# A change to a kernel

A Trainium2 kernel in Tile. Each change is traced through the code before it is run; then its result is given, and at the end why.

## The inputs

From the reference program:

~~~python
D_MODEL = 1024
BATCH = 1
SEQ = 1024
DEPTH = 1
EPS = 1e-6
DN_HEADS = 8
DN_DK = 128
DN_DV = 128
DN_QK_WIDTH = DN_HEADS * DN_DK
DN_WIDTH = DN_HEADS * DN_DV
CONV_K = 4
CHUNK = 64
DIL_CONFIGS = ((128, 1), (512, 4), (2048, 16))
HEADS_PER_GROUP = 4
ATTN_HEADS = HEADS_PER_GROUP * len(DIL_CONFIGS)
ATTN_HEAD_DIM = 64
ATTN_WIDTH = ATTN_HEADS * ATTN_HEAD_DIM
ATTN_BLOCK = 128
IN_SPLITS = (DN_QK_WIDTH, DN_QK_WIDTH, DN_WIDTH, DN_WIDTH, DN_HEADS, DN_HEADS,
             ATTN_WIDTH, ATTN_WIDTH, ATTN_WIDTH, ATTN_WIDTH, D_MODEL, D_MODEL)
N_IN = sum(IN_SPLITS)
kernel_name = "hybrid_gated_deltanet_dilated_attn_block"
_drawn_inputs = setup_inputs
def setup_inputs(seed: int = 0) -> dict:
    key = jax.random.key(seed)
    ks = jax.random.split(key, 16)
    f32 = jnp.float32
    d = D_MODEL
    x = jax.random.normal(ks[0], (BATCH, SEQ, d), f32)
    c = jax.random.normal(ks[1], (BATCH, d), f32)
    norm_w = 1.0 + 0.02 * jax.random.normal(ks[2], (DEPTH, d), f32)
    ada_w = jax.random.normal(ks[3], (DEPTH, d, 3 * d), f32) * d ** -0.5
    ada_b = 0.01 * jax.random.normal(ks[4], (DEPTH, 3 * d), f32)
    w_in = jax.random.normal(ks[5], (DEPTH, d, N_IN), f32) * d ** -0.5
    conv_w = jax.random.normal(ks[6], (DEPTH, CONV_K, 2 * DN_QK_WIDTH + DN_WIDTH), f32) * CONV_K ** -0.5
    a_log = jnp.log(jax.random.uniform(ks[7], (DEPTH, DN_HEADS), f32, 1.0, 16.0))
    dt = jnp.exp(jax.random.uniform(ks[8], (DEPTH, DN_HEADS), f32, np.log(1e-3), np.log(1e-1)))
    dt_bias = dt + jnp.log(-jnp.expm1(-dt))
    dn_norm_w = 1.0 + 0.02 * jax.random.normal(ks[9], (DEPTH, DN_DV), f32)
    w_proj_a = jax.random.normal(ks[10], (DEPTH, DN_WIDTH, d), f32) * DN_WIDTH ** -0.5
    w_proj_b = jax.random.normal(ks[11], (DEPTH, ATTN_WIDTH, d), f32) * ATTN_WIDTH ** -0.5
    w_out = jax.random.normal(ks[12], (DEPTH, d, d), f32) * d ** -0.5
    final_norm_w = 1.0 + 0.02 * jax.random.normal(ks[13], (d,), f32)
    return {"x": x, "c": c, "norm_w": norm_w, "ada_w": ada_w, "ada_b": ada_b, "w_in": w_in,
            "conv_w": conv_w, "a_log": a_log, "dt_bias": dt_bias, "dn_norm_w": dn_norm_w,
            "w_proj_a": w_proj_a, "w_proj_b": w_proj_b, "w_out": w_out, "final_norm_w": final_norm_w}
def setup_inputs(seed=0):
    import zlib
    import numpy as np
    out = dict(_drawn_inputs(seed))
    spreads = {}
    factors = {'norm_w': 6.119, 'ada_b': 7.57, 'dn_norm_w': 22.413, 'final_norm_w': 7.445}
    for name, (base, spread) in spreads.items():
        noise = np.random.default_rng([zlib.crc32(name.encode()), seed]).standard_normal(out[name].shape)
        drawn = base * np.exp(spread * noise) if base else spread * noise
        out[name] = __import__('jax').numpy.asarray(drawn.astype(out[name].dtype))
    for name, factor in factors.items():
        out[name] = (out[name] * factor).astype(out[name].dtype)
    return out
~~~

## The kernel

This version passes the check below. Parts that the changes do not touch are left out, as marked.

~~~python
from contextlib import ExitStack
import concourse.bass as bass
import concourse.tile as tile
from concourse import mybir
from concourse._compat import with_exitstack
F32 = mybir.dt.float32
F32R = mybir.dt.float32r
AF = mybir.ActivationFunctionType
OP = mybir.AluOpType
AX = mybir.AxisListType
PSUM = bass.MemoryType.PSUM
DRAM = bass.MemoryType.DRAM
P = 128
T = 1024
D = 1024
H = 8
EPS = 1e-6
BIG = 1e30
LOADS = "s x0 s x1 s x2 s x3 x4 x5 x6 x7 a0 w00 w10 a1 a2 a3 w01 a4 a5 a6 a7 w11"
LAG = 2
FIRST = 2
INFLIGHT = 4
NBIG = 34
ORDER = ("q0 B0 v0 q1 z0 g v1 g z1 g g B1", "k0 k1 q0 v0 z0 g q1 v1 g z1 g B2", "k0 k1 q0 v0 z0 g q1 v1 g z1 g g",
         "k0 k1 q0 v0 z0 g q1 v1 g z1 g g")
NW = 8
TABLE = {AF.Silu: "silu", AF.Exp: "exp", AF.Tanh: "exp", AF.Sigmoid: "sigmoid", AF.Ln: "ln"}
def _free(ap):
    n = 1
    for s in list(ap.shape)[1:]:
        n *= s
    return n
class Event:
    def __init__(self):
        self.t = None
class Slots:
    def __init__(self, sched, pool, tag, n, shape):
        self.s, self.pool, self.tag, self.n, self.shape = sched, pool, tag, n, shape
        self.free_at = [0.0] * n
        self.count = 0
        self.debt = 0
    def get(self, dtype=F32, shape=None, add=None, owed=0):
        while len(self.free_at) <= (0 if add is None else self.debt + add):
            yield lambda: len(self.free_at) > (0 if add is None else self.debt + add)
        self.debt += (add or 0) - owed
        self.free_at.sort()
        t = self.free_at.pop(0)
        if t > self.s.now():
            yield t
        self.count += 1
        return self.pool.tile(shape or self.shape, dtype, tag=self.tag, name=f"{self.tag}{self.count}")
    def put(self, n=1, t=None):
        for _ in range(n):
            self.free_at.append(self.s.cur_last() if t is None else t)
class Stream:
    def __init__(self, gen, prio, name):
        self.gen, self.prio, self.name = gen, prio, name
        self.time = 0.0
        self.last = 0.0
        self.done = {}
        self.block = None
class Engine:
    def __init__(self, sched, eng, name):
        self._s, self._e, self._n = sched, eng, name
    def __getattr__(self, op):
        f = getattr(self._e, op)
        def call(*a, **k):
            r = f(*a, **k)
            self._s.book(self._n, op, k.get("out", a[0] if a else None), a, k)
            return r
        return call
class Sched:
    def __init__(self, nc):
        self.clk = dict(pe=600.0, act=600.0, dve=600.0, pool=600.0, dma=600.0)
        self.streams = []
        self.cur = None
        self.pe = Engine(self, nc.tensor, "pe")
        self.act = Engine(self, nc.scalar, "act")
        self.dve = Engine(self, nc.vector, "dve")
        self.pool = Engine(self, nc.gpsimd, "pool")
        self.sp = Engine(self, nc.sync, "dma")
        self.table = None
    def now(self):
        return self.clk["pe"]
    def cur_last(self):
        return max(self.cur.last, self.now()) if self.cur else self.now()
# ... lines 87 to 137 left out
    def chain(self, e, n=1):
        self.clk[e] += 125 * n
        self.cur.done[e] += 125 * n
        self.cur.last = max(self.cur.last, self.cur.done[e])
    def add(self, gen, prio, name=""):
        s = Stream(gen, prio, name)
        s.time = self.now()
        self.streams.append(s)
        self.streams.sort(key=lambda q: q.prio)
        return s
    def set(self, ev):
        ev.t = self.cur_last()
    def ready(self, s):
        b = s.block
        if b is None:
            return s.time
        if isinstance(b, Slots):
            return s.time if b.free_at else None
        if callable(b):
            return s.time if b() else None
        for e in b:
            if e.t is None:
                return None
        return max([s.time] + [e.t for e in b])
    def step(self, s):
        self.cur = s
        s.last = self.now()
        s.done = {}
        s.block = None
        try:
            w = next(s.gen)
        except StopIteration:
            self.streams.remove(s)
            self.cur = None
            return
        if w is None:
            s.time = s.last
        elif isinstance(w, (int, float)):
            s.time = w
        else:
            s.time = self.now()
            s.block = [w] if isinstance(w, Event) else w
        self.cur = None
# ... lines 181 to 207 left out
def hybrid_block_kernel(ctx: ExitStack, tc: tile.TileContext, x, c, norm_w, ada_w, ada_b, w_tiles, w_vb0, w_vb1,
                        w_vb2, conv_w, a_log, dt_bias, dn_norm_w, w_pa, w_pb, w_out, final_norm_w, consts, out):
    nc = tc.nc
    S = Sched(nc)
    pe, act, dve, pool, sp = S.pe, S.act, S.dve, S.pool, S.sp
    cp = ctx.enter_context(tc.tile_pool(name="const", bufs=1))
    bigp = ctx.enter_context(tc.tile_pool(name="big", bufs=NBIG))
    wrp = ctx.enter_context(tc.tile_pool(name="wr", bufs=2))
    whp = ctx.enter_context(tc.tile_pool(name="wh", bufs=NW - 2))
    midp = ctx.enter_context(tc.tile_pool(name="mid", bufs=6))
    smp = ctx.enter_context(tc.tile_pool(name="small", bufs=6))
    pjp = ctx.enter_context(tc.tile_pool(name="pj", bufs=2, space=PSUM))
    sbp = ctx.enter_context(tc.tile_pool(name="sb", bufs=4, space=PSUM))
    dp = ctx.enter_context(tc.tile_pool(name="dram", bufs=1, space=DRAM))
    ctx.enter_context(tc.manual_schedule())
    big = Slots(S, bigp, "big", NBIG, [P, T])
# ... lines 224 to 229 left out
    def const(shape, name, dtype=F32):
        return cp.tile(shape, dtype, name=name)
# ... lines 232 to 237 left out
    cw = const([P, 24, 4], "cw")
    dnw = const([P, 1], "dnw")
    one_row = const([1, P], "one_row")
    alog = const([P, 8], "alog")
# ... lines 242 to 248 left out
    gsm = const([P, 8, 64], "gsm")
    beta, gg, egc, negegc, dec, gl, g_lo32, tmp64 = (gsm[:, i] for i in range(8))
    s_all = const([P, 64], "s_all")
    ds_all = const([P, 64], "ds_all")
    TT = [const([P, 8, P], f"TT{i}") for i in range(2)]
    Xb = [const([P, 8, 64], f"Xb{i}") for i in range(2)]
    st_a = [const([P, 8, 4, 2], f"sta{g}") for g in range(3)]
    fg_a = [const([P, 4, 8], f"fga{g}") for g in range(3)]
    bet_d = [dp.tile([64, T], F32, name=f"nd{i}") for i in range(4)]
    xd_d = [dp.tile([64, T], F32, name=f"xd{i}") for i in range(4)]
    vb_d = [dp.tile([P, 2048], F32, name=f"vbd{g}") for g in range(3)]
    ya_d = [dp.tile([P, T], F32, name=f"yad{h}") for h in range(H)]
    gate_d = [dp.tile([P, T], F32, name=f"gd{j}") for j in range(16)]
    row_d = dp.tile([1, T], F32, name="rowd")
    fg_d = [dp.tile([32, P], F32, name=f"fgd{g}") for g in range(3)]
    g_d = dp.tile([64, P], F32, name="grow")
    ot_d = [dp.tile([P, T], F32, name=f"otd{h}") for h in range(H)]
    vt_d = [dp.tile([P, T], F32, name=f"vtd{h}") for h in range(H)]
    kt_d = [dp.tile([P, T], F32, name=f"ktd{h}") for h in range(H)]
    st_d = dp.tile([T, 3, 8], F32, name="std")
# ... lines 269 to 279 left out
    def bcast_rows(ap1d, n):
        return bass.AP(tensor=ap1d.tensor, offset=ap1d.offset, ap=[[0, P], [1, n]])
# ... lines 282 to 306 left out
    def restart():
        S.cur.done, S.cur.last = {}, S.now()
    def load_x(a, b):
        for i in range(a, b):
            xs[i] = yield from big.get()
            restart()
            sp.dma_start(xs[i], x[i * P:(i + 1) * P, :])
            S.set(ev_x[i])
    def w_half(i, q):
        u = units[i]
        restart()
        sp.dma_start(u.raw[:, q * 512:q * 512 + 512], u.src[:, q * 512:q * 512 + 512])
        S.set(u.half_raw[q])
    aw = {}
    ev_aw = [Event() for _ in range(16)]
    def ada_fetch(kk):
        for j in (8 + kk, kk):
            aw[j] = yield from big.get()
            restart()
            sp.dma_start(aw[j], ada_w[j * P:(j + 1) * P, :])
            S.set(ev_aw[j])
    def load_late():
        yield ev_h[3][1]
        sp.dma_start(cst[:, 128:1056], consts[:, 128:1056])
        sp.dma_start(cw, conv_w)
        sp.dma_start(alog, bcast_rows(a_log, 8))
        sp.dma_start(dtb, bcast_rows(dt_bias, 8))
        sp.dma_start(dnw, dn_norm_w)
        yield
        S.set(ev_dma_small)
    def consts_start():
        dve.memset(pw[:, 0], -0.5)
        dve.memset(pw[:, 1], 0.5)
        for i in range(2):
            pool.memset(TT[i], 0.0)
            pool.memset(Xb[i], 0.0)
        dve.memset(one_row, 1.0)
        yield ev_row
        for hf in range(2):
            pb = yield from sb.get()
            pe.matmul(pb, one_row, scb[1][0:1, hf * 512:(hf + 1) * 512], start=True, stop=True)
            yield
            if hf == 0:
# ... lines 350 to 354 left out
    def ln_start():
        junk = yield from big.get()
        live = [8]
        def one(i):
# ... lines 359 to 362 left out
            yield
            pool.tensor_tensor(rstd0[:, s_], rstd0[:, s_], pw[:, 0, 0:1], op=OP.pow)
            yield
            dve.tensor_scalar(xs[i], xs[i], rstd0[:, s_], None, op0=OP.mult)
# ... lines 367 to 378 left out
    def ada_dot(j, aw):
        mdt = yield from big.get()
        dve.scalar_tensor_tensor(mdt, aw, 1.0, scb[0], op0=OP.mult, op1=OP.mult, accum_out=mod[:, j:j + 1])
        dve.tensor_tensor(mod[:, j:j + 1], mod[:, j:j + 1], adab[:, j:j + 1], op=OP.add)
        big.put()
# ... lines 384 to 407 left out
    def h_stream():
        while todo_h:
# ... lines 410 to 427 left out
            sb.put()
            pool.tensor_tensor(lo[:, sl], h32, hi[:, sl].bitcast(F32), op=OP.subtract)
            mid.put()
            S.set(ev_h[kk][hf])
# ... lines 432 to 438 left out
    units = []
    def w_unit(src, n, free_k=None):
        u = W()
        u.src, u.n, u.ev, u.raw_ev = src, n, Event(), Event()
        units.append(u)
        return u
    def w_load():
        yield ev_loaded
        for u in units[FIRST:]:
            u.raw = yield from wr.get(shape=[P, u.n])
            sp.dma_start(u.raw, u.src)
            S.set(u.raw_ev)
            yield S.now()
    def w_split():
        yield lambda: hasattr(units[FIRST - 1], "half_raw")
        for u in units[0:FIRST]:
            u.pool = big if u is units[2] else wh
            u.hi = yield from u.pool.get(F32R, shape=[P, u.n])
            u.lo = yield from u.pool.get(F32R, shape=[P, u.n])
        for q in range(2):
            for u in units[0:FIRST]:
# ... lines 460 to 477 left out
    def three(pt, whi, wlo, khi, klo, first, last):
        for w, m, a, z in ((whi, khi, first, False), (whi, klo, False, False), (wlo, khi, False, last)):
            for hf in range(2):
                sl = slice(hf * 512, hf * 512 + 512)
                pe.matmul(pt[:, sl], w, m[:, sl], start=a, stop=z)
            yield S.now()
    KT, QT, VT, ZT = {}, {}, {}, {}
# ... lines 485 to 488 left out
    QB, KB, VB, ZB = {}, {}, {}, {}
# ... lines 490 to 518 left out
    def silu_out(pt, store, i, ev):
        act.activation(store[i], pt, AF.Silu)
        pj.put()
        S.set(ev)
        return
        yield
    def perm(ap, g):
        if g == 0:
            return ap
        r = 4 if g == 1 else 8
        return ap.rearrange("p (u r) -> p r u", r=r)
    def qk_out(pt, store, i, scale, ev):
        g = i // 2
        dst = store[i]
        if g:
            r = 4 if g == 1 else 8
            dst = dst.rearrange("p (r u) -> p r u", r=r)
        act.activation(dst, perm(pt, g), AF.Copy, scale=scale)
        pj.put()
        S.set(ev)
        return
        yield
    def gate_out(pt, j):
        t = GT[j]
        act.activation(t, pt, AF.Tanh, scale=0.5)
        pj.put()
        yield
        sp.dma_start(gate_d[j], t)
        S.set(ev_gate[j])
        big.put()
    GT = {}
    prog = []
    def feat(kind, idx):
        base = dict(qA=0, kA=8, vA=16, zA=24, qB=32, kB=38, zB=44, gA=50, gB=58)[kind]
        u = w_unit(w_tiles[base + idx], T)
        prog.append((kind, idx, u))
    def vtile(g):
        src = (w_vb0, w_vb1, w_vb2)[g]
        n = 272 if g == 0 else 256
        us = []
        for k0, k1 in ((0, 3), (3, 6), (6, 8)):
            us.append(w_unit(src[:, k0 * n:k1 * n], (k1 - k0) * n))
        prog.append(("vB", g, us))
    gates = [("gA", i) for i in range(8)] + [("gB", i) for i in range(8)]
    def gate_tile():
        if gates:
            feat(*gates.pop(0))
# ... lines 566 to 583 left out
    def finish(kind, idx, pt):
        if kind == "kA":
            return conv(pt, 8 + idx, KT, idx, ev_k[idx])
        if kind == "qA":
            return conv(pt, idx, QT, idx, ev_q[idx])
# ... lines 589 to 599 left out
    def out_store(kind, idx):
        st = dict(kA=KT, qA=QT, vA=VT, zA=ZT, qB=QB, kB=KB, zB=ZB, gA=GT, gB=GT)[kind]
        i = idx + 8 if kind == "gB" else idx
        add = dict(kA=4 - idx % 2, qA=1, qB=(4, 0, 4, 0, 4, 0)[idx % 6]).get(kind, 0)
        st[i] = yield from big.get(add=add)
    def v_cols(g, i):
        if g == 0:
            return lambda t: t[:, i * P:(i + 1) * P]
        if g == 1:
            r, ub = divmod(i, 2)
            return lambda t: t.rearrange("p (u r) -> p r u", r=4)[:, r, ub * P:(ub + 1) * P]
        return lambda t: t.rearrange("p (u r) -> p r u", r=8)[:, i, :]
    def v_evac(pt, g, i2, last):
        vt = VB[g]
        n = 272 if g == 0 else 256
        src = pt.rearrange("p (a b) -> p a b", a=2)
        dst = vt[i2 // 2].rearrange("p (a b) -> p a b", a=4)
        a0 = (i2 % 2) * 2
        act.activation(dst[:, a0:a0 + 2, :], src[:, :, 0:256], AF.Copy)
        if g == 0:
            dve.tensor_copy(ba[:, 2 * i2:2 * i2 + 2, :], src[:, :, 256:272])
        pj.put()
        if last:
# ... lines 623 to 630 left out
    def projections():
# ... lines 632 to 658 left out
        def first_end(q):
            kind, idx, u = prog[q]
            yield part[q]
            u.pool.put(2)
            yield from finish(kind, idx, pts[q])
        for q in range(FIRST):
            for hf in range(2):
                S.add(first(q, hf), 2.1 + 0.01 * (2 * q + hf), f"proj{q}{hf}")
            S.add(first_end(q), 2.2, f"{prog[q][0]}{prog[q][1]}")
        yield [e for q in range(FIRST) for e in part[q]]
        for n, (kind, idx, u) in enumerate(prog):
            if n < FIRST:
                continue
            lastp = n == len(prog) - 1
            if kind == "vB":
                w = 272 if idx == 0 else 256
                VB[idx] = []
                for _ in range(2):
                    t = yield from big.get(add=0)
                    VB[idx].append(t)
                for i2 in range(4):
                    pt = yield from pj.get()
                    for kk in range(8):
                        uu = u[kk // 3]
                        if i2 == 0:
                            yield uu.ev
                        c0 = (kk % 3) * w
                        hi, lo = hT[kk]
                        for i in (2 * i2, 2 * i2 + 1):
                            cols = v_cols(idx, i)
                            o = pt[:, (i % 2) * 512:(i % 2) * 512 + w]
                            pe.matmul(o, cols(hi), uu.hi[:, c0:c0 + w], start=kk == 0, stop=False)
                            pe.matmul(o, cols(hi), uu.lo[:, c0:c0 + w], start=False, stop=False)
                            pe.matmul(o, cols(lo), uu.hi[:, c0:c0 + w], start=False, stop=kk == 7)
                        if i2 == 3 and kk in (2, 5, 7):
                            wh.put(2)
                        yield S.now()
                    S.add(v_evac(pt, idx, i2, i2 == 3), 10, f"vB{idx}{i2}")
                continue
            yield from out_store(kind, idx)
            if lastp:
                S.set(ev_tail)
            pt = yield from pj.get()
            yield u.ev
            for kk in range(8):
                yield from three(pt, u.hi[:, kk * P:(kk + 1) * P], u.lo[:, kk * P:(kk + 1) * P], *hT[kk], kk == 0, kk == 7)
                if lastp:
                    big.put(2)
            wh.put(2)
            S.add(finish(kind, idx, pt), 10, f"{kind}{idx}")
        yield from tail_products()
    def stats_stream():
        yield ev_ba
        yield ev_dma_small
        v = "p i h -> p h i"
        bi = ba.rearrange("p i n -> p n i")
        b3 = beta.rearrange("p (h i) -> p h i", h=8)
        g3 = gg.rearrange("p (h i) -> p h i", h=8)
        t3 = tmp64.rearrange("p (h i) -> p h i", h=8)
        l3 = g_lo32.rearrange("p (h i) -> p h i", h=8)
        act.activation(b3, bi[:, 0:8, :], AF.Sigmoid)
        dve.tensor_tensor(g3, bi[:, 8:16, :], dtb[:, :, None].to_broadcast([P, 8, 8]), op=OP.add)
        act.activation(t3, g3, AF.Abs)
        act.activation(t3, t3, AF.Exp, scale=-1.0)
        act.activation(t3, t3, AF.Ln, bias=1.0)
        act.activation(alog, alog, AF.Exp)
        dve.scalar_tensor_tensor(g3, g3, 0.0, t3, op0=OP.max, op1=OP.add)
        dve.scalar_tensor_tensor(g3, g3, -1.0, alog[:, :, None].to_broadcast([P, 8, 8]), op0=OP.mult, op1=OP.mult)
        yield
        pb = yield from sb.get()
        pe.transpose(pb[0:64, 0:P], gg, ident)
        yield
        gt = yield from sq.get()
        act.activation(gt[0:64, :], pb[0:64, 0:P], AF.Copy)
        sb.put()
        yield
        sp.dma_start(g_d, gt[0:64, :])
        sq.put()
        S.set(ev_g)
        pb = yield from sb.get()
        pe.matmul(pb[:, 0:64], upper, gg, start=True, stop=True)
        pe.matmul(pb[:, 64:128], later, gg, start=True, stop=True)
        pe.matmul(pb[:, 128:192], ones, gg, start=True, stop=True)
        yield
        act.activation(egc, pb[:, 0:64], AF.Exp)
        act.activation(dec, pb[:, 64:128], AF.Exp)
        act.activation(gl, pb[:, 128:192], AF.Exp)
        sb.put()
        dve.tensor_scalar(negegc, egc, -1.0, None, op0=OP.mult)
        S.set(ev_stats)
    ev_stats = Event()
    ev_dma_small = Event()
    DT, KP, NT, AT, VR = {}, {}, {}, {}, {}
    ev_n = [Event() for _ in range(H)]
    ev_kp = [Event() for _ in range(H)]
    ev_ik = [Event() for _ in range(H)]
    ev_d = [Event() for _ in range(H)]
    ev_s = [Event() for _ in range(H)]
    ev_T = [Event() for _ in range(H)]
    ev_vr = [Event() for _ in range(H)]
    ev_A = [Event() for _ in range(H)]
    ev_xd = [Event() for _ in range(4)]
    ev_ya = [Event() for _ in range(H)]
    ev_o = [Event() for _ in range(H)]
    ev_ttfree = [Event() for _ in range(H)]
    kss = const([P, H, 8], "kss")
    qss = const([P, H, 8], "qss")
    qpart = const([P, 2, 32], "qpart")
    kpart = const([P, 2, 32], "kpart")
    ik = const([P, H, 8], "ik")
    mo = const([P, H, 8], "mo")
    junk2 = const([P, P], "junk2")
    ev_g = Event()
    g_rows = g_d.rearrange("(h i) p -> h (i p)", h=8)
    def d_stream(h):
        yield [ev_g, ev_stats]
        if h >= 2:
            yield ev_n[h - 2]
        yield lambda: h in KT
        d = yield from big.get(owed=1)
        sp.dma_start(d, g_rows[h:h + 1, :].to_broadcast([P, T]))
        yield
        for i in range(8):
            sl = slice(i * P, (i + 1) * P)
            dve.tensor_tensor_scan(d[:, sl], d[:, sl], strict, 0.0, op0=OP.add, op1=OP.mult)
        yield
        act.activation(d, d, AF.Exp)
        yield
        d3 = d.rearrange("p (a b) -> p a b", a=8)
        pool.tensor_tensor(d3, d3, upper[:, None, :].to_broadcast([P, 8, P]), op=OP.mult)
        DT[h] = d
        S.set(ev_d[h])
    def feature_sums(src, part, dst):
        for hf in range(2):
            s2 = yield from mid.get()
            act.activation(s2, src[:, hf * 512:hf * 512 + 512], AF.Square)
            yield
            s3 = yield from mid.get()
            dve.transpose(s3, s2)
            S.chain("dve")
            dve.tensor_reduce(part[:, 16 * hf:16 * hf + 16], s3.rearrange("p (j d) -> p j d", d=32), AX.X, OP.add)
            mid.put(2)
            yield
        pb = yield from sb.get()
        for m in range(4):
            pe.matmul(pb[32 * m:32 * m + 32, 0:8], fold, part[:, m:32:4], start=True, stop=True)
        yield
        act.activation(dst, pb[:, 0:8], AF.Copy)
        sb.put()
    def k_stream(h):
        yield ev_k[h]
        yield ev_dma_small
        hs = slice(h * 8, h * 8 + 8)
        yield from feature_sums(KT[h], kpart[:, h % 2], kss[:, h])
        yield
        yield ev_stats
        t = ik[:, h]
        dve.tensor_scalar(t, kss[:, h], EPS, None, op0=OP.add)
        dve.reciprocal(s_all[:, hs], t)
        dve.tensor_tensor(s_all[:, hs], s_all[:, hs], beta[:, hs], op=OP.mult)
        dve.tensor_tensor(ds_all[:, hs], s_all[:, hs], dec[:, hs], op=OP.mult)
        S.chain("dve", 3)
        S.set(ev_s[h])
        yield
        pool.tensor_tensor(t, t, pw[:, 1], op=OP.pow)
        S.set(ev_ik[h])
    def kp_stream(h):
        yield ev_k[h]
        kp = yield from big.get(owed=1)
        yield from turn(KT[h], kp, kt_d[h])
        yield ev_s[h]
        kp3 = kp.rearrange("p (a b) -> p a b", a=8)
        pool.tensor_tensor(kp3, kp3, ds_all[:, h * 8:h * 8 + 8, None].to_broadcast([P, 8, P]), op=OP.mult)
        KP[h] = kp
        S.set(ev_kp[h])
    def n_stream(h):
        yield [ev_d[h], ev_s[h]]
        kt, d = KT[h], DT[h]
        n = yield from big.get(owed=1)
        for hf in range(2):
            pb = yield from sb.get()
            for i in range(4):
                sl = slice((4 * hf + i) * P, (4 * hf + i + 1) * P)
                pe.matmul(pb[:, i * P:(i + 1) * P], kt[:, sl], kt[:, sl], start=True, stop=True)
            yield
            for i in range(4):
                ci = 4 * hf + i
                sl = slice(ci * P, (ci + 1) * P)
                dve.scalar_tensor_tensor(n[:, sl], pb[:, i * P:(i + 1) * P], s_all[:, h * 8 + ci:h * 8 + ci + 1],
                                         d[:, sl], op0=OP.mult, op1=OP.mult)
            sb.put()
        n3 = n.rearrange("p (c f) -> p c f", c=8)
        nv = bet_d[h // 2].rearrange("(h c b) (e f) -> h b e c f", h=2, c=8, b=4, e=32)
        yield
        for b in range(4):
            sp.dma_start(nv[h % 2, b], n3[32 * b:32 * b + 32, :, 32 * b:32 * b + 32])
        NT[h] = n
        S.set(ev_n[h])
    def inv_stream(p):
        yield [ev_n[2 * p], ev_n[2 * p + 1]]
        xx = yield from big.get(owed=1)
        tm = yield from mid.get()
        xv = xx[0:64, :]
        sp.dma_start(xv, bet_d[p])
        yield
        pool.memset(xv[:, 0:T:33], 1.0)
        x3 = xv.rearrange("p (k l) -> p k l", k=32)
        for j in range(31):
            a, w = 31 - j, j + 1
            tv = tm[0:64, 0:a * w].rearrange("p (k l) -> p k l", k=a)
            dve.tensor_tensor(tv, x3[:, j, j + 1:, None].to_broadcast([64, a, w]),
                              x3[:, j:j + 1, 0:w].to_broadcast([64, a, w]), op=OP.mult)
            S.chain("dve")
            dve.tensor_tensor(x3[:, j + 1:, 0:w], x3[:, j + 1:, 0:w], tv, op=OP.subtract)
            S.chain("dve")
            if j % 3 == 2:
                yield
        mid.put()
        pool.affine_select(xv.rearrange("p (k l) -> p k l", k=32), xv.rearrange("p (k l) -> p k l", k=32),
                           pattern=[[1, 32], [-1, 32]], compare_op=OP.is_ge, fill=0.0, base=0, channel_multiplier=0)
        yield
        sp.dma_start(xd_d[p], xv)
        big.put()
        S.set(ev_xd[p])
    def merge_stream(h):
        yield ev_xd[h // 2]
        if h >= 2:
            yield ev_ttfree[h - 2]
        i = h % 2
        tt, xb, n = TT[i], Xb[i], NT[h]
        n3 = n.rearrange("p (c f) -> p c f", c=8)
        xv = xd_d[h // 2].rearrange("(h c b) (k l) -> h b k c l", h=2, c=8, b=4, k=32)
        for b in range(4):
            off = 32 if b == 1 else 0
            sp.dma_start(xb[32 * b:32 * b + 32, :, off:off + 32], xv[i, b])
        yield
        for b in range(4):
            off = 32 if b == 1 else 0
            r = slice(32 * b, 32 * b + 32)
            dve.transpose(tt[r, :, 32 * b:32 * b + 32], xb[r, :, off:off + 32])
        yield
        pb = yield from sb.get()
        for b0, b1 in ((0, 1), (2, 3)):
            r0, r1 = slice(32 * b0, 32 * b0 + 32), slice(32 * b1, 32 * b1 + 32)
            for c_ in range(8):
                pe.matmul(pb[r1, c_ * 32:c_ * 32 + 32], n3[r0, c_, r1], xb[r0, c_, 0:32], start=True, stop=True)
        yield
        pn = yield from mid.get()
        act.activation(pn[32:64, 0:256], pb[32:64, 0:256], AF.Copy, scale=-1.0)
        act.activation(pn[96:128, 0:256], pb[96:128, 0:256], AF.Copy, scale=-1.0)
        sb.put()
        yield
        pb = yield from sb.get()
        for b0, b1 in ((0, 1), (2, 3)):
            r0, r1 = slice(32 * b0, 32 * b0 + 32), slice(32 * b1, 32 * b1 + 32)
            for c_ in range(8):
                cs = slice(c_ * 32, c_ * 32 + 32)
                pe.matmul(pb[r0, cs], pn[r1, cs], tt[r1, c_, r1], start=True, stop=True)
                if b0 == 0:
                    pe.matmul(pb[r1, cs], tt[r1, c_, r1], pn[r1, cs], start=True, stop=True)
        yield
        pv = pb.rearrange("p (c f) -> p c f", f=32)
        act.activation(tt[0:32, :, 32:64], pv[0:32, 0:8, :], AF.Copy)
        act.activation(tt[64:96, :, 96:128], pv[64:96, 0:8, :], AF.Copy)
        dve.tensor_copy(xb[32:64, :, 0:32], pv[32:64, 0:8, :])
        sb.put()
        mid.put()
        yield
        pb = yield from sb.get()
        lo, up = slice(0, 64), slice(64, 128)
        for c_ in range(8):
            cs = slice(c_ * 64, c_ * 64 + 64)
            pe.matmul(pb[up, cs], n3[lo, c_, up], xb[lo, c_, :], start=True, stop=True)
        yield
        pn = yield from mid.get()
        act.activation(pn[up, :], pb[up, :], AF.Copy, scale=-1.0)
        sb.put()
        yield
        pb = yield from sb.get()
        for c_ in range(8):
            cs = slice(c_ * 64, c_ * 64 + 64)
            pe.matmul(pb[lo, cs], pn[up, cs], tt[up, c_, up], start=True, stop=True)
        yield
        dve.tensor_copy(tt[lo, :, up], pb[lo, :].rearrange("p (c f) -> p c f", f=64))
        sb.put()
        mid.put()
        big.put()
        S.set(ev_T[h])
    def q_stream(h):
        yield ev_q[h]
        yield ev_n[h]
        kt, qt, d = KT[h], QT[h], DT[h]
        for hf in range(2):
            pb = yield from sb.get()
            for i in range(4):
                sl = slice((4 * hf + i) * P, (4 * hf + i + 1) * P)
                pe.matmul(pb[:, i * P:(i + 1) * P], kt[:, sl], qt[:, sl], start=True, stop=True)
            yield
            for i in range(4):
                ci = 4 * hf + i
                sl = slice(ci * P, (ci + 1) * P)
                dve.scalar_tensor_tensor(d[:, sl], pb[:, i * P:(i + 1) * P], s_all[:, h * 8 + ci:h * 8 + ci + 1],
                                         d[:, sl], op0=OP.mult, op1=OP.mult)
            sb.put()
        AT[h] = d
        S.set(ev_A[h])
    def qsum_stream(h):
        yield ev_q[h]
        yield ev_dma_small
        yield from feature_sums(QT[h], qpart[:, h % 2], qss[:, h])
    def turn(src, dst, bounce):
        t = yield from big.get()
        dve.transpose(t, src)
        yield
        sp.dma_start(bounce, t)
        big.put()
        yield
        bv = bounce.rearrange("(b r) (i j d) -> j r i b d", b=4, i=8, j=4)
        for j in range(4):
            sp.dma_start(dst[32 * j:32 * j + 32, :].rearrange("r (i b d) -> r i b d", i=8, b=4), bv[j])
        yield
    def v_stream(h):
        yield ev_v[h]
        yield ev_ik[h]
        vr = VT[h]
        yield from turn(vr, vr, vt_d[h])
        v3 = vr.rearrange("p (a b) -> p a b", a=8)
        dve.tensor_tensor(v3, v3, ik[:, h, :, None].to_broadcast([P, 8, P]), op=OP.mult)
        VR[h] = vr
        S.set(ev_vr[h])
    def rec_stream(h):
        yield [ev_vr[h], ev_A[h], ev_T[h], ev_kp[h]]
        kt, qt, kp, vr, at, tt = KT[h], QT[h], KP[h], VR[h], AT[h], TT[h % 2]
        o = yield from big.get(owed=1)
        st = None
        for c_ in range(8):
            i = h * 8 + c_
            sl = slice(c_ * P, (c_ + 1) * P)
            if c_:
                pb = yield from sb.get()
                pe.matmul(pb[:, 0:P], kt[:, sl], st, start=True, stop=True)
                pe.matmul(pb[:, P:2 * P], qt[:, sl], st, start=True, stop=True)
                yield
                r = yield from sq.get()
                dve.scalar_tensor_tensor(r, pb[:, 0:P], negegc[:, i:i + 1], vr[:, sl], op0=OP.mult, op1=OP.add)
                act.activation(o[:, sl], pb[:, P:2 * P], AF.Copy, scale=egc[:, i:i + 1])
                sb.put()
                yield
                rr = r
            else:
                rr = vr[:, sl]
            pb = yield from sb.get()
            pe.matmul(pb[:, 0:P], tt[:, c_, :], rr, start=True, stop=True)
            yield
            w = yield from sq.get()
            act.activation(w, pb[:, 0:P], AF.Copy)
            sb.put()
            if c_:
                sq.put()
            yield
            pb = yield from sb.get()
            if c_ < 7:
                pe.matmul(pb[:, 0:P], kp[:, sl], w, start=True, stop=True)
            pe.matmul(pb[:, P:2 * P], at[:, sl], w, start=True, stop=True)
            yield
            if c_ < 7:
                sn = yield from sq.get()
                if c_:
                    dve.scalar_tensor_tensor(sn, st, gl[:, i:i + 1], pb[:, 0:P], op0=OP.mult, op1=OP.add)
                    sq.put()
                else:
                    dve.tensor_copy(sn, pb[:, 0:P])
                st = sn
            if c_:
                dve.tensor_tensor(o[:, sl], pb[:, P:2 * P], o[:, sl], op=OP.add)
            else:
                dve.tensor_copy(o[:, sl], pb[:, P:2 * P])
            sb.put()
            sq.put()
            yield
            act.activation(junk2, o[:, sl], AF.Square, accum_out=mo[:, h, c_:c_ + 1])
            if c_ == 7:
                sq.put()
                yield
        S.set(ev_ttfree[h])
        big.put(5)
        q8, m8 = qss[:, h], mo[:, h]
        dve.tensor_scalar(q8, q8, EPS, P * EPS, op0=OP.add, op1=OP.mult)
        dve.scalar_tensor_tensor(m8, m8, 1.0 / P, q8, op0=OP.mult, op1=OP.add)
        yield
        pool.tensor_tensor(m8, m8, pw[:, 0], op=OP.pow)
        o3 = o.rearrange("p (a b) -> p a b", a=8)
        pool.tensor_tensor(o3, o3, m8[:, :, None].to_broadcast([P, 8, P]), op=OP.mult)
        yield
        yield from turn(o, o, ot_d[h])
        yield ev_z[h]
        z = ZT[h]
        dve.scalar_tensor_tensor(z, o, dnw, z, op0=OP.mult, op1=OP.mult)
        big.put()
        yield
        sp.dma_start(ya_d[h], z)
        big.put()
        S.set(ev_ya[h])
    OG = {}
    ev_og = [Event() for _ in range(3)]
    pend = [0, 0, 0]
    def attn_unit(g, i2, ti):
        qt, kt = QB[2 * g + ti], KB[2 * g + ti]
        tiles = []
        for i in (2 * i2, 2 * i2 + 1):
            prev = (g == 0 and i > 0) or (g == 1 and i % 2 == 1)
            tiles.append((i, i % 2, (i - 1) * P if prev else i * P, 256 if prev else 128))
        pbs = []
        for hd in range(2):
            pb = yield from sb.get()
            pbs.append(pb)
        for i, a, k0, nk in tiles:
            for hd in range(2):
                r = slice(64 * hd, 64 * hd + 64)
                pe.matmul(pbs[hd][:, a * 256:a * 256 + nk], qt[r, i * P:(i + 1) * P], kt[r, k0:k0 + nk], start=True,
                          stop=True)
        yield
        sms = []
        for hd in range(2):
            h4 = 2 * ti + hd
            sm = yield from mid.get()
            sms.append(sm)
            for i, a, k0, nk in tiles:
                msk = amask2 if g == 2 else amask if nk == 256 else amask[:, P:2 * P]
                dve.tensor_tensor_reduce(sm[:, a * 256:a * 256 + nk], pbs[hd][:, a * 256:a * 256 + nk], msk, 1.0, 3e38,
                                         op0=OP.add, op1=OP.min, accum_out=st_a[g][:, i, h4, 0:1])
            sb.put()
            yield
            for i, a, k0, nk in tiles:
                s_ = sm[:, a * 256:a * 256 + nk]
                act.activation(s_, s_, AF.Exp, bias=st_a[g][:, i, h4, 0:1], scale=-1.0,
                               accum_out=st_a[g][:, i, h4, 1:2])
        yield
        pts = []
        for hd in range(2):
            pb = yield from sb.get()
            n = 0
            for i, a, k0, nk in tiles:
                for b in range(nk // P):
                    pe.transpose(pb[:, n * P:(n + 1) * P], sms[hd][:, a * 256 + b * P:a * 256 + (b + 1) * P], ident)
                    n += 1
            yield
            mid.put()
            pt = yield from mid.get()
            act.activation(pt[:, 0:n * P], pb[:, 0:n * P], AF.Copy)
            sb.put()
            pts.append(pt)
        yield
        pb = yield from sb.get()
        n = 0
        for i, a, k0, nk in tiles:
            nb = nk // P
            for b in range(nb):
                ki = k0 // P + b
                for hd in range(2):
                    h4 = 2 * ti + hd
                    vv = VB[g][ki // 4].rearrange("p (a f) -> p a f", a=4)[:, ki % 4, h4 * 64:h4 * 64 + 64]
                    pe.matmul(pb[64 * hd:64 * hd + 64, a * P:(a + 1) * P], vv, pts[hd][:, n * P:(n + 1) * P],
                              start=b == 0, stop=b == nb - 1)
                n += 1
        yield
        dve.tensor_copy(OG[g][ti][:, 2 * i2 * P:2 * (i2 + 1) * P], pb[:, 0:2 * P])
        sb.put()
        mid.put(2)
        pend[g] += 1
        if pend[g] == 8:
            S.set(ev_og[g])
    def attn_group(g):
        yield [ev_vbd[g], ev_qb[2 * g]]
        VB[g] = []
        for q in range(2):
            t = yield from big.get(owed=1)
            sp.dma_start(t, vb_d[g][:, q * T:(q + 1) * T])
            VB[g].append(t)
        S.set(ev_vb[g])
        yield [ev_vb[g], ev_qb[2 * g], ev_qb[2 * g + 1], ev_kb[2 * g], ev_kb[2 * g + 1]]
        if g:
            yield ev_og[g - 1]
        OG[g] = []
        for q in range(2):
            t = yield from big.get(owed=1)
            OG[g].append(t)
        todo = [(i, ti) for i in range(4) for ti in range(2)]
        live = [0]
        def worker():
            while todo:
                i, ti = todo.pop(0)
                yield from attn_unit(g, i, ti)
            live[0] -= 1
        for q in range(2):
            live[0] += 1
            S.add(worker(), 6, f"attn{g}w{q}")
        yield ev_og[g]
        yield lambda: live[0] == 0
        big.put(6)
        sg = st_a[g]
        if g == 0:
            sp.dma_start(st_d.rearrange("(i p) g n -> p i g n", p=P)[:, :, 0], sg.rearrange("p i h s -> p i (h s)"))
        elif g == 1:
            dv = st_d.rearrange("(b p r) g n -> r p b g n", r=4, b=2)
            s4 = sg.rearrange("p (r b) h s -> p r b (h s)", b=2)
            for r in range(4):
                sp.dma_start(dv[r, :, :, 1], s4[:, r])
        else:
            sp.dma_start(st_d.rearrange("(p i) g n -> p i g n", p=P)[:, :, 2], sg.rearrange("p i h s -> p i (h s)"))
        S.set(ev_sg[g])
    ev_sg = [Event() for _ in range(3)]
    ev_yb = [Event() for _ in range(6)]
    def combine(g):
        yield ev_sg
        yield ev_yas[7]
        scr = yield from mid.get()
        sa = scr[:, 0:192].rearrange("p (i n) -> p i n", i=8)
        zt = scr[:, 192:288].rearrange("p (i g h) -> p i g h", i=8, g=3)
        zu = scr[:, 288:320].rearrange("p (i h) -> p i h", i=8)
        fg = fg_a[g]
        fi = fg.rearrange("p h i -> p i h")
        if g == 0:
            sp.dma_start(sa, st_d.rearrange("(i p) g n -> p i (g n)", p=P))
        elif g == 1:
            sv = st_d.rearrange("(b p r) g n -> r p b (g n)", r=4, b=2)
            s4 = sa.rearrange("p (r b) n -> p r b n", b=2)
            for r in range(4):
                sp.dma_start(s4[:, r], sv[r])
        else:
            sp.dma_start(sa, st_d.rearrange("(p i) g n -> p i (g n)", p=P))
        yield
        s5 = sa.rearrange("p i (g h s) -> p i g h s", g=3, s=2)
        dve.tensor_tensor(zu, s5[:, :, 0, :, 0], s5[:, :, 1, :, 0], op=OP.min)
        dve.tensor_tensor(zu, zu, s5[:, :, 2, :, 0], op=OP.min)
        for q in range(3):
            dve.tensor_tensor(zt[:, :, q], zu, s5[:, :, q, :, 0], op=OP.subtract)
        S.chain("dve", 3)
        yield
        act.activation(zt, zt, AF.Exp)
        yield
        for q in range(3):
            dst = zu if q == 0 else fi
            dve.tensor_tensor(dst, zt[:, :, q], s5[:, :, q, :, 1], op=OP.mult)
            if q:
                dve.tensor_tensor(zu, zu, fi, op=OP.add)
        dve.reciprocal(zu, zu)
        dve.tensor_tensor(fi, zt[:, :, g], zu, op=OP.mult)
        S.chain("dve", 7)
        yield
        pb = yield from sb.get()
        pe.transpose(pb[0:32, 0:P], fg.rearrange("p h i -> p (h i)"), ident)
        yield
        act.activation(scr[0:32, 320:320 + P], pb[0:32, 0:P], AF.Copy)
        sb.put()
        yield
        sp.dma_start(fg_d[g], scr[0:32, 320:320 + P])
        mid.put()
        yield
        rows4 = fg_d[g].rearrange("(h i) p -> h (i p)", h=4)
        for ti in range(2):
            og = OG[g][ti]
            for q in range(2):
                sl = slice(q * 512, q * 512 + 512)
                fx = yield from mid.get()
                for hd in range(2):
                    sp.dma_start(fx[64 * hd:64 * hd + 64, :],
                                 rows4[2 * ti + hd:2 * ti + hd + 1, sl].to_broadcast([64, 512]))
                yield
                dve.tensor_tensor(og[:, sl], fx, og[:, sl], op=OP.mult)
                mid.put()
            S.add(apply_gate(g, ti), 7.6, f"apply{g}{ti}")
    def apply_gate(g, ti):
        yield ev_zb[2 * g + ti]
        z, og = ZB[2 * g + ti], OG[g][ti]
        if g == 0:
            dve.tensor_tensor(z, og, z, op=OP.mult)
        else:
            r = 4 if g == 1 else 8
            dve.tensor_tensor(perm(z, g), perm(z, g), og.rearrange("p (r u) -> p r u", r=r), op=OP.mult)
        big.put()
        S.set(ev_yb[2 * g + ti])
    YA, YB, MG, WO, M = {}, {}, {}, {}, {}
# ... lines 1242 to 1248 left out
    rows = {}
    def split(dst, i, src, ev, slots=None, add=None, owed=0, eng=None):
        hi = yield from (slots or big).get(F32R, add=add, owed=owed)
        lo = yield from (slots or big).get(F32R, add=add)
        act.activation(hi, src, AF.Copy)
        yield
        (eng or dve).tensor_tensor(lo, src, hi.bitcast(F32), op=OP.subtract)
        dst[i] = (hi, lo)
        S.set(ev)
    ya_todo = list(range(8))
# ... lines 1259 to 1280 left out
    def yb_split():
        yield ev_m[0]
        for i in range(6):
            yield ev_yb[i]
            yield from split(YB, i, ZB[i], ev_ybs[i], add=0)
            big.put()
    def gate_load(j):
        t = yield from big.get(owed=1 if j < 8 else 0)
        sp.dma_start(t, gate_d[j])
        return t
    def pa_out(pt, t, j):
        dve.scalar_tensor_tensor(t, t, 1.0, pt, op0=OP.add, op1=OP.mult)
        pj.put()
        M[j] = t
        S.set(ev_m[j])
        return
        yield
    def pb_out(pt, j, t):
        dve.scalar_tensor_tensor(t, t, 1.0, pt, op0=OP.add, op1=OP.mult)
        pj.put()
        yield ev_m[j]
        dve.tensor_tensor(t, t, M[j], op=OP.add)
        big.put()
        yield
        yield from split(MG, j, t, ev_mg[j], owed=1)
        big.put()
    FROM_WH = (0, 1, 7)
    def wo_split():
        yield pb_units[7].ev
        for k_ in (0, 1, 2, 3, 4, 5, 6, 7):
            t = yield from wr.get()
            sp.dma_start(t, w_out[k_ * P:(k_ + 1) * P, :])
            S.add(wo_one(k_, t), 8.2 + 0.01 * k_, f"wo{k_}")
    def wo_one(k_, t):
        yield
        yield from split(WO, k_, t, ev_wo[k_], eng=pool, *((wh,) if k_ in FROM_WH else ()), **({} if k_ in FROM_WH else dict(add=0)))
        wr.put()
    def rows_stream():
        yield ev_mg[0]
        for nm, src in (("gate", row_d.to_broadcast([P, T])), ("fw", bcast_rows(final_norm_w, T))):
            t = yield from big.get()
            sp.dma_start(t, src)
            rows[nm] = t
        S.set(ev_rows)
    fss = const([P, 8], "fss")
    def out_stream(pt, i, xt):
# ... lines 1327 to 1336 left out
        yield
        pool.tensor_tensor(f, f, pw[:, 0, 0:1], op=OP.pow)
        yield
        dve.scalar_tensor_tensor(xt, t, f, rows["fw"], op0=OP.mult, op1=OP.mult)
# ... lines 1341 to 1343 left out
    def out_last(pts, i, xt, done):
        t = yield from big.get()
        j2 = yield from mid.get()
        for q, sl in enumerate(PIECES):
# ... lines 1348 to 1351 left out
            act.activation(j2[:, 0:_free(t[:, sl])], t[:, sl], AF.Square, accum_out=fl[:, q:q + 1])
            (dve if q else pool).tensor_tensor(t[:, sl], t[:, sl], rows["fw"][:, sl], op=OP.mult)
            yield
            if q:
                dve.tensor_tensor(fl[:, 0:1], fl[:, 0:1], fl[:, q:q + 1], op=OP.add)
        f = fl[:, 0:1]
        dve.tensor_scalar(f, f, 1.0 / D, EPS, op0=OP.mult, op1=OP.add)
        pool.tensor_tensor(f, f, pw[:, 0, 0:1], op=OP.pow)
        lo, up = slice(0, 512), slice(512, T)
        act.activation(xt[:, lo], t[:, lo], AF.Copy, scale=f)
# ... lines 1362 to 1364 left out
    PIECES = [slice(0, 512), slice(512, 768), slice(768, 1024)]
# ... lines 1366 to 1370 left out
        def pa_begin(j):
            t = yield from gate_load(j)
            pt = yield from pj.get()
            pa[j] = (pt, t)
        def pa_step(j, kk):
            u = pa_units[j]
            yield [u.ev, ev_yas[kk]]
            yield from three(pa[j][0], u.hi[:, kk * P:(kk + 1) * P], u.lo[:, kk * P:(kk + 1) * P], *YA[kk], kk == 0, kk == 7)
            if kk == 7:
                wh.put(2)
                S.add(pa_out(*pa[j], j), 8, f"pa{j}")
# ... lines 1382 to 1405 left out
        def begin(i):
            xt = yield from big.get()
            sp.dma_start(xt, x[i * P:(i + 1) * P, :])
            pt = yield from pj.get()
            return xt, pt
# ... lines 1411 to 1464 left out
    for h in range(H):
# ... lines 1466 to 1470 left out
        S.add(n_stream(h), 4.4 + h * 0.01, f"n{h}")
        S.add(kp_stream(h), 4.5 + h * 0.01, f"kp{h}")
        S.add(k_stream(h), 4.6 + h * 0.01, f"k{h}")
        S.add(d_stream(h), 4.8 + h * 0.01, f"d{h}")
# ... lines 1475 to 1492 left out
    def tiles(m):
        k, n = m.shape
        return m.reshape(k // P, P, n // P, P).transpose(2, 1, 0, 3).reshape(n // P, P, k)
    def rows(m):
        k, n = m.shape
        return m.reshape(k // P, P, n).transpose(1, 0, 2).reshape(P, (k // P) * n)
# ... lines 1499 to 1527 left out
def kernel(**inputs):
# ... lines 1529 to 1534 left out
    for name, v in _layout(inputs).items():
        v = _np.ascontiguousarray(v)
        arrays[f"in_{name}_dram"] = v
        args.append(nc.dram_tensor(f"in_{name}_dram", v.shape, mybir.dt.from_np(v.dtype), kind="ExternalInput").ap())
    args.append(nc.dram_tensor("out_0_dram", (T, D), F32, kind="ExternalOutput").ap())
# ... lines 1540 to 1544 left out
~~~

## The check

Each version is built for the chip and then run in the instruction-level simulator with its race detector on. The run must end, and the outputs must be finite and agree with the reference within bounds. A version can fail by a data race, a semaphore race, a deadlock, NaN or inf, wrong values, a read of memory that it has not written, or a refusal by the build. The simulator fills memory that was never written with NaN and refuses most reads of bytes that still belong to an earlier tile. Tile gives a tile its slot at its first write; tiles of one tag take their slots in the order in which the code first writes them, while other ready work may be reordered; a deadlock over slots is found when the kernel is built.

## Change 1, to the kernel above

~~~diff
--- before.py
+++ after.py
@@ -824,11 +824,19 @@
         S.set(ev_ik[h])
     def kp_stream(h):
         yield ev_k[h]
+        t = yield from big.get()
+        dve.transpose(t.rearrange("p (j i d) -> p i j d", j=4, i=8), KT[h].rearrange("p (i j d) -> p i j d", i=8, j=4))
+        yield
+        sp.dma_start(kt_d[h], t)
+        bv = kt_d[h].rearrange("(b r) (j f) -> j r b f", b=4, j=4)
+        for j in range(4):
+            sp.dma_start(t[32 * j:32 * j + 32, :].rearrange("r (b f) -> r b f", b=4), bv[j])
+        yield
+        yield ev_s[h]
         kp = yield from big.get(owed=1)
-        yield from turn(KT[h], kp, kt_d[h])
-        yield ev_s[h]
-        kp3 = kp.rearrange("p (a b) -> p a b", a=8)
-        pool.tensor_tensor(kp3, kp3, ds_all[:, h * 8:h * 8 + 8, None].to_broadcast([P, 8, P]), op=OP.mult)
+        pool.tensor_tensor(kp.rearrange("p (i b d) -> p b i d", b=4, i=8), t.rearrange("p (b i d) -> p b i d", b=4, i=8),
+                           ds_all[:, None, h * 8:h * 8 + 8, None].to_broadcast([P, 4, 8, 32]), op=OP.mult)
+        big.put()
         KP[h] = kp
         S.set(ev_kp[h])
     def n_stream(h):
@@ -968,23 +976,23 @@
         yield from feature_sums(QT[h], qpart[:, h % 2], qss[:, h])
     def turn(src, dst, bounce):
         t = yield from big.get()
-        dve.transpose(t, src)
+        dve.transpose(t.rearrange("p (j i d) -> p i j d", j=4, i=8), src.rearrange("p (i j d) -> p i j d", i=8, j=4))
         yield
         sp.dma_start(bounce, t)
         big.put()
         yield
-        bv = bounce.rearrange("(b r) (i j d) -> j r i b d", b=4, i=8, j=4)
+        bv = bounce.rearrange("(b r) (j f) -> j r b f", b=4, j=4)
         for j in range(4):
-            sp.dma_start(dst[32 * j:32 * j + 32, :].rearrange("r (i b d) -> r i b d", i=8, b=4), bv[j])
+            sp.dma_start(dst[32 * j:32 * j + 32, :].rearrange("r (b f) -> r b f", b=4), bv[j])
         yield
     def v_stream(h):
         yield ev_v[h]
         yield ev_ik[h]
         vr = VT[h]
         yield from turn(vr, vr, vt_d[h])
-        v3 = vr.rearrange("p (a b) -> p a b", a=8)
-        dve.tensor_tensor(v3, v3, ik[:, h, :, None].to_broadcast([P, 8, P]), op=OP.mult)
-        VR[h] = vr
+        v3 = vr.rearrange("p (b a d) -> p b a d", b=4, a=8)
+        dve.tensor_tensor(v3, v3, ik[:, h, None, :, None].to_broadcast([P, 4, 8, 32]), op=OP.mult)
+        VR[h] = v3
         S.set(ev_vr[h])
     def rec_stream(h):
         yield [ev_vr[h], ev_A[h], ev_T[h], ev_kp[h]]
@@ -1000,13 +1008,14 @@
                 pe.matmul(pb[:, P:2 * P], qt[:, sl], st, start=True, stop=True)
                 yield
                 r = yield from sq.get()
-                dve.scalar_tensor_tensor(r, pb[:, 0:P], negegc[:, i:i + 1], vr[:, sl], op0=OP.mult, op1=OP.add)
+                dve.scalar_tensor_tensor(r.rearrange("p (b d) -> p b d", b=4), pb[:, 0:P].rearrange("p (b d) -> p b d", b=4),
+                                         negegc[:, i:i + 1], vr[:, :, c_, :], op0=OP.mult, op1=OP.add)
                 act.activation(o[:, sl], pb[:, P:2 * P], AF.Copy, scale=egc[:, i:i + 1])
                 sb.put()
                 yield
                 rr = r
             else:
-                rr = vr[:, sl]
+                rr = vr[:, :, 0, :]
             pb = yield from sb.get()
             pe.matmul(pb[:, 0:P], tt[:, c_, :], rr, start=True, stop=True)
             yield
@@ -1053,7 +1062,10 @@
         yield from turn(o, o, ot_d[h])
         yield ev_z[h]
         z = ZT[h]
-        dve.scalar_tensor_tensor(z, o, dnw, z, op0=OP.mult, op1=OP.mult)
+        z4 = z.rearrange("p (i b d) -> p b i d", b=4, i=8)
+        o4 = o.rearrange("p (b i d) -> p b i d", b=4, i=8)
+        for b in range(4):
+            dve.scalar_tensor_tensor(z4[:, b], o4[:, b], dnw, z4[:, b], op0=OP.mult, op1=OP.mult)
         big.put()
         yield
         sp.dma_start(ya_d[h], z)
~~~

### Trace

1. The diff, hunk by hunk.
 - Hunk 1, `kp_stream`: `turn` is replaced by inline code. It takes a `big` tile `t`, runs a DVE transpose with permuted output, stores to `kt_d[h]`, makes four reloads into `t`, waits on `ev_s[h]`, takes `kp`, runs one Pool multiply that permutes back, and does one `big.put()`.
 - Hunk 2, `turn`: the transpose output order becomes (j i d), and the bounce view and destination view become (b f) with f = 256.
 - Hunk 2, `v_stream`: the multiply uses a (b a d) view, and `VR[h]` is now a 4-D view.
 - Hunk 3, `rec_stream`: `vr[:, sl]` becomes `vr[:, :, c_, :]` or `vr[:, :, 0, :]`.
 - Hunk 4, end of `rec_stream`: the multiply with `z` becomes four instructions over b.
 - No PSUM pool, const tile or manual semaphore changes.

2. Index map of the old `turn`. The DVE transpose works on 32x32 blocks: `t[32b+r, 128i+32j+d] = src[32b+d, 128i+32j+r]`. The reload gave `dst[32j+r, 128i+32b+d] = src[32b+d, 128i+32j+r]`, which is a full 128x128 transpose per chunk i.

3. Index map of the new `turn`. The input view `"p (i j d) -> p i j d"` has steps 128, 32, 1. The output view `"p (j i d) -> p i j d"` has i step 32, j step 256, d step 1. Both have shape [128, 8, 4, 32], and each innermost run of 32 is one block.
 - `t[32b+r, 256j+32i+d] = src[32b+d, 128i+32j+r]`.
 - First block (i=0, j=0): columns 0..31 to 0..31.
 - Middle block (i=3, j=2): source columns 448..479 go to 512+96 = 608..639.
 - Last block (i=7, j=3): 992..1023 go to 768+224 = 992..1023. All 32 blocks are covered once.
 - Does the transpose accept blocks that do not sit side by side? `merge_stream` already issues `dve.transpose(tt[r, :, 32 * b:32 * b + 32], xb[r, :, off:off + 32])` with blocks 128 elements apart on one side and 64 on the other, so a stepped block order works. The new output has three free dims, one more than that.

4. Bounce reload. `bv = bounce.rearrange("(b r) (j f) -> j r b f", b=4, j=4)` gives `bv[j]` of shape [32, 4, 256]. The destination `dst[32*j:32*j+32, :]` viewed as `"r (b f) -> r b f"` is also [32, 4, 256]. So `dst[32j+r, 256b+32i+d] = src[32b+d, 128i+32j+r]`. The partition comes from dim 0 only on the SBUF side, and runs are 256 floats. The result is the old transpose with columns ordered (b i d) instead of (i b d). Every consumer of `turn` must follow that order: `v_stream` and `rec_stream` (`o`) remain callers in the printed code, and `kp_stream` no longer calls it.

5. `v_stream`. `v3 = vr.rearrange("p (b a d) -> p b a d", b=4, a=8)` is [128, 4, 8, 32] with a = chunk. `ik[:, h, None, :, None]` is [128, 1, 8, 1], broadcast to steps 0, 1, 0. Partition 32j+r is the token in the chunk and `ik[p, h, a]` is its factor, as before. The operands need three free dims at most, which fits the 3-D patterns that the Trainium skill (DVE: scalar operands, raw-bit mode, write accounting and state across instructions) names for a two-tensor instruction. The in-place read and write use identical patterns.

6. `rec_stream` reads. `vr[:, :, c_, :]` is [128, 4, 32], steps 256 and 1, offset 32c_.
 - c_=1: columns 32..63, 288..319, 544..575, 800..831, that is features 32b+d of chunk 1.
 - c_=4: base 128. c_=7: the last run is 768+224..1023, in range.
 - `r` and `pb[:, 0:P]` are both viewed (b d), so feature 32b+d lands at column 32b+d of `r`. The later matmul reads `r` flat and matches.
 - `scalar_tensor_tensor` reads one PSUM tensor and one SBUF tensor, which is legal.

7. c_=0: `rr = vr[:, :, 0, :]` goes to `pe.matmul(pb[:, 0:P], tt[:, c_, :], rr, ...)`. The output is [128, 128] and the moving operand [128, 4, 32], both 128 elements per partition, in the order 32b+d. Is a moving operand of two free dims legal when the output is written with one? An operand is a start address with several step and count pairs, so the hardware form has room. The printed code has stepped moving operands (`part[:, m:32:4]`, `cols(lo)` as stationary) but none whose rank differs from the output. Whether the builder compares shapes or element counts is not visible. No printed line refuses it, and this remains an open risk rather than a fault.

8. `kp_stream` arithmetic. `t` after reload holds [token 32j+r, (b i d)]. The Pool multiply writes `kp.rearrange("p (i b d) -> p b i d", b=4, i=8)`, that is column 128i+32b+d, from `t` column 256b+32i+d, times `ds_all[:, None, h*8:h*8+8, None]` over i. So `kp` is back in the old order, and `kp[:, sl]` as stationary is unchanged. All 1024 columns are written: 4·8·32. Pool touches SBUF only.

9. Hazards on `t` in `kp_stream`. The store `sp.dma_start(kt_d[h], t)` reads `t`, then four loads on the same queue overwrite `t`. Could a load land before the store has read, or before `kt_d` is written? The Trainium skill (DMA: Bandwidth & Descriptors) says that one queue does not order dependent DMAs and that the completion semaphore must be waited for. `kt_d[h]` and `t` are both pool tiles, and Tile derives the read-after-write on `kt_d` and the write-after-read on `t` from their access history, emitting the waits itself. `manual_schedule` fixes the order, while no explicit semaphore appears anywhere in the printed kernel. The `yield` that stood between store and load only guided the order of issue and carried no wait. The loads form a complete write: four strips of 32 partitions, each 4·256 columns.

10. Removed waits in `kp_stream`: none. `ev_k[h]` still precedes the read of `KT[h]`, and `ev_s[h]` still precedes the read of `ds_all`.

11. Slot accounting. Previously `kp` (owed=1) was taken, then `t` inside `turn` was taken and returned; `kp` alone was held over `ev_s`. Now `t` alone is held over `ev_s`, then `kp` is taken and `t` returned. Gets are 2, puts 1, the same as before, and the peak is again 2.
 - Can `kp` starve? `out_store` for kA uses `add=4 - idx % 2`, so an even head reserves four units (d, kp, n, xx) and an odd head three. `debt` keeps counting `kp` until it is taken, so later adders are held back longer, never less.
 - Bad case: exactly four free at an even head. `t`, d, n and xx take all four and `kp` finds none. `inv_stream` then ends with `big.put()` without needing `kp`, and `merge_stream` also ends with a `big.put()` without needing `kp`. One free slot appears and `kp` proceeds.
 - Two heads: t0 and t1 waiting on `ev_s` hold as many slots as kp0 and kp1 held before. `ev_s` needs `mid` and `sb` tiles through `feature_sums`, with `ev_stats`, not `big`. No cycle appears in the printed lines; left-out code such as `conv` and `run` cannot be checked.

12. Order of first writes. `t` is written by the transpose immediately after its get, and `kp` by the Pool multiply immediately after its get. `big.put()` follows the last read of `t`. So a slot is handed on only after every access to its earlier tile has been emitted, and a Pool wait for `kp`'s slot depends only on earlier instructions.

13. End of `rec_stream`. `o` before `turn` is [token, 128i + feature], and after it [feature, 256b+32i+d]. `z4 = z.rearrange("p (i b d) -> p b i d", ...)` selects token 128i+32b+d, and `o4[:, b]` is 256b+32i+d, so the two agree. Each instruction has shape [128, 8, 32]; b=0..3 covers all of `z`. `dnw` is a [P, 1] scalar per feature. `z` is in place on identical patterns, and the four parts are disjoint. The next `big.put()` returns `o` after the last reader.

14. `mo` and the scale by `m8` run before `turn`, on the old (a b) layout of `o`, and are unaffected. `book` takes these calls with more dims; `_free` multiplies all dims after the first, so it handles them, though `book` itself is left out.

15. Weighing. The layout change is consistent in all three consumers, dependencies remain on tracked tiles, and slot demand has the same peak. The riskiest new access is the rank-3 moving operand `vr[:, :, 0, :]`, with the three-dim transpose output next. For the first, equal element counts (4·32 against 128) and the operand's step and count form argue for acceptance; for the second, the stepped transpose in `merge_stream` does. A build refusal is the main alternative and a slot deadlock the second. The forecast is that the version passes.

Verdict before the run: it passes the check (chance of passing: 82 in 100).

### Result

The version passed the check.

## Why change 1 passed

A near version was refused by the build:

~~~text
AssertionError: matmul: the stationary operand (lhsT) lowers to [[1024, 128], [256, 4], [1, 32]], which must be a [K, M] pattern with exactly one free dimension (got 3 dims including the partition dim); slice or rearrange lhsT so its free dims merge (the compiler back end: "RHS AP can only have one free dimension")
  line 206, in run: self.step(best)
  line 168, in step: w = next(s.gen)
  line 1022, in rec_stream: pe.matmul(pb[:, 0:P], kp[:, :, c_, :], w, start=True, stop=True)
  line 68, in call: r = f(*a, **k)
~~~

From that version to this one:

~~~diff
--- before.py
+++ after.py
@@ -825,10 +825,18 @@
     def kp_stream(h):
         yield ev_k[h]
+        t = yield from big.get()
+        dve.transpose(t.rearrange("p (j i d) -> p i j d", j=4, i=8), KT[h].rearrange("p (i j d) -> p i j d", i=8, j=4))
+        yield
+        sp.dma_start(kt_d[h], t)
+        bv = kt_d[h].rearrange("(b r) (j f) -> j r b f", b=4, j=4)
+        for j in range(4):
+            sp.dma_start(t[32 * j:32 * j + 32, :].rearrange("r (b f) -> r b f", b=4), bv[j])
+        yield
+        yield ev_s[h]
         kp = yield from big.get(owed=1)
-        yield from turn(KT[h], kp, kt_d[h])
-        yield ev_s[h]
-        kp3 = kp.rearrange("p (b a d) -> p b a d", b=4, a=8)
-        pool.tensor_tensor(kp3, kp3, ds_all[:, None, h * 8:h * 8 + 8, None].to_broadcast([P, 4, 8, 32]), op=OP.mult)
-        KP[h] = kp3
+        pool.tensor_tensor(kp.rearrange("p (i b d) -> p b i d", b=4, i=8), t.rearrange("p (b i d) -> p b i d", b=4, i=8),
+                           ds_all[:, None, h * 8:h * 8 + 8, None].to_broadcast([P, 4, 8, 32]), op=OP.mult)
+        big.put()
+        KP[h] = kp
         S.set(ev_kp[h])
     def n_stream(h):
@@ -1020,5 +1028,5 @@
             pb = yield from sb.get()
             if c_ < 7:
-                pe.matmul(pb[:, 0:P], kp[:, :, c_, :], w, start=True, stop=True)
+                pe.matmul(pb[:, 0:P], kp[:, sl], w, start=True, stop=True)
             pe.matmul(pb[:, P:2 * P], at[:, sl], w, start=True, stop=True)
             yield
~~~

The layout change leaves the columns of every `turn` result in (b i d) order, so one chunk becomes four runs of 32 that lie 256 elements apart. The easiest place to break is a matmul that takes such a chunk as its stationary operand. In `rec_stream`, `kp` is that operand: `pe.matmul(pb[:, 0:P], kp[:, sl], w, ...)`. It stays legal because `kp_stream` multiplies out of `t` into `kp.rearrange("p (i b d) -> p b i d", b=4, i=8)`, which puts the columns back in chunk order, so `kp[:, sl]` is 128 adjacent elements.

The near version kept the (b a d) order in `kp` and passed `kp[:, :, c_, :]`. The build refused it: lhsT lowers to `[[1024, 128], [256, 4], [1, 32]]`, where exactly one free dimension is allowed. That rule comes from the message.

`rr = vr[:, :, 0, :]` has the same two free dims but is the moving operand, and the passing build shows that it is accepted there. The values hold because every other reader follows the order: `v3`, `vr[:, :, c_, :]`, and `z4` against `o4`. The tile `t`, which `turn` took and returned before, is returned after the Pool multiply, its last reader.

The trace in hindsight. The forecast was right. Steps 7 and 8 decided it: step 7 asked whether a matmul operand may have two free dims, and step 8 showed `kp` restored to chunk order, "`kp[:, sl]` as stationary is unchanged". The trace never stated that the stationary operand allows only one free dim, which is why step 8 matters for the build as well as for the values.
One statement in step 11 is false: that `ev_s` needs `ev_stats` but "not `big`". `stats_stream` waits for `ev_ba` and reads `ba`, which `v_evac` fills only after `projections` has taken two tiles with `big.get(add=0)`, and the debt that those gets must exceed still counts `kp` while `t` is held. The forecast did not suffer, because the version built. Step 7's argument from the hardware form was a guess about the builder. The pass settles that doubt for the moving operand, and step 3's doubt about the transpose output with three free dims. Step 11 rested partly on left-out streams; the pass settles its deadlock doubt for this version. Recounted: 32 blocks, 4·8·32 = 1024 columns, two gets and one put.

To carry over. When a layout change splits a tile's columns into separated runs, check each matmul that reads it by role: without `perf_mode=DoubleRow`, the stationary operand must lower to one free dimension, while a moving operand with two was accepted here.
